# A change to a kernel

A Trainium2 kernel in raw Bass. Each change is traced through the code before it is run; then its result is given, and at the end why.

## The inputs

From the reference program:

~~~python
D_MODEL = 1024
BATCH = 1
SEQ = 1024
DEPTH = 2
DEC_BATCH = 8
DEC_SEQ = 8
PAST_LEN = 1024
PAGE_SIZE = 128
HEAD_DIM = 64
A_HEADS = 16
A_KV_HEADS = 4
A_GROUP = A_HEADS // A_KV_HEADS
A_WINDOW = 128
A_Q_W = A_HEADS * HEAD_DIM
A_KV_W = A_KV_HEADS * HEAD_DIM
A_QKV_WIDTH = A_Q_W + 2 * A_KV_W
B_SLOTS = 8
B_PATTERNS = ((128, 1), (512, 4), (2048, 16))
B_N_GROUPS = len(B_PATTERNS)
B_HEADS = B_N_GROUPS * B_SLOTS
B_MAX_WINDOW = max(w for w, _ in B_PATTERNS)
D_FF = -(-8 * D_MODEL // (3 * 256)) * 256
N_A_LAYERS = DEPTH // 2
N_B_LAYERS = DEPTH - N_A_LAYERS
BLOCK = 128
EPS = 1e-6
NEG = -1e30
kernel_name = 'yoco_swa_sink_dilated_decode_step'
_drawn_inputs = setup_inputs
def setup_inputs(seed: int = 0) -> dict:
    key = jax.random.key(seed)
    ks = jax.random.split(key, 18)
    wa = min(A_WINDOW, PAST_LEN)
    wb = min(B_MAX_WINDOW, PAST_LEN)
    def nrm(k, shape, scale=1.0):
        return scale * jax.random.normal(k, shape, jnp.float32)
    return {
        'x_prompt': nrm(ks[0], (BATCH, SEQ, D_MODEL)),
        'x_sample': nrm(ks[1], (DEC_BATCH, DEC_SEQ, D_MODEL)),
        'cache_a_k': nrm(ks[2], (N_A_LAYERS, DEC_BATCH, wa, A_KV_HEADS, HEAD_DIM)),
        'cache_a_v': nrm(ks[3], (N_A_LAYERS, DEC_BATCH, wa, A_KV_HEADS, HEAD_DIM)),
        'cache_b_k': nrm(ks[4], (DEC_BATCH, wb, B_SLOTS, HEAD_DIM)),
        'cache_b_v': nrm(ks[5], (DEC_BATCH, wb, B_SLOTS, HEAD_DIM)),
        'g_attn': 1.0 + nrm(ks[6], (DEPTH, D_MODEL), 0.05),
        'g_ffn': 1.0 + nrm(ks[7], (DEPTH, D_MODEL), 0.05),
        'w_qkv_a': nrm(ks[8], (N_A_LAYERS, D_MODEL, A_QKV_WIDTH), D_MODEL ** -0.5),
        'sinks_a': nrm(ks[9], (N_A_LAYERS, A_HEADS), 0.5),
        'w_o_a': nrm(ks[10], (N_A_LAYERS, A_Q_W, D_MODEL), A_Q_W ** -0.5),
        'g_kv': 1.0 + nrm(ks[11], (D_MODEL,), 0.05),
        'w_kv_s': nrm(ks[12], (D_MODEL, 2 * B_SLOTS * HEAD_DIM), D_MODEL ** -0.5),
        'w_q_b': nrm(ks[13], (N_B_LAYERS, D_MODEL, B_HEADS * HEAD_DIM), D_MODEL ** -0.5),
        'w_o_b': nrm(ks[14], (N_B_LAYERS, B_SLOTS * HEAD_DIM, D_MODEL), (B_SLOTS * HEAD_DIM) ** -0.5),
        'w_gate_up': nrm(ks[15], (DEPTH, D_MODEL, 2 * D_FF), D_MODEL ** -0.5),
        'w_down': nrm(ks[16], (DEPTH, D_FF, D_MODEL), D_FF ** -0.5),
        'g_final': 1.0 + nrm(ks[17], (D_MODEL,), 0.05),
    }
def setup_inputs(seed=0):
    import zlib
    import numpy as np
    out = dict(_drawn_inputs(seed))
    spreads = {}
    factors = {}
    for name, (base, spread) in spreads.items():
        noise = np.random.default_rng([zlib.crc32(name.encode()), seed]).standard_normal(out[name].shape)
        drawn = base * np.exp(spread * noise) if base else spread * noise
        out[name] = __import__('jax').numpy.asarray(drawn.astype(out[name].dtype))
    for name, factor in factors.items():
        out[name] = (out[name] * factor).astype(out[name].dtype)
    return out
~~~

## The kernel

This version passes the check below. Parts that the changes do not touch are left out, as marked.

~~~python
import numpy as np
import concourse.bass as bass
from concourse import mybir
from concourse.alu_op_type import AluOpType as ALU
F32 = mybir.dt.float32
F32R = mybir.dt.float32r
ACT = mybir.ActivationFunctionType
P = 128
DM = 1024
SEQ = 1024
NEWB, NEWT = 8, 8
NEW = NEWB * NEWT
TOK = SEQ + NEW
KT = DM // P
HD = 64
A_HEADS, A_KV, A_GRP = 16, 4, 4
# ... lines 17 to 24 left out
SCALE = HD ** -0.5
UNSCALE = 1.0 / SCALE
CH = ((0, 384), (384, 384), (768, TOK - 768))
MT = -(-TOK // P)
# ... lines 29 to 44 left out
class Plan:
    def __init__(self):
        self.first, self.groups, self.count, self.depth, self.order = {}, {}, {}, {}, []
# ... lines 48 to 56 left out
    def end(self, name):
        return self.first[name] + self.count[name]
    def next(self, name):
        at = self.order.index(name) + 1
# ... lines 61 to 63 left out
PLAN = Plan()
def program(nc, t):
    from contextlib import ExitStack
    ctx = ExitStack()
    with ctx:
        base = [16512]
        def at(name, shape, off, dt=F32):
            return nc.alloc_sbuf_tensor_at(name, shape, dt, offset=off)
# ... lines 72 to 76 left out
        XT = at("XT", [P, KT * TOK], take(KT * W4))
        o_xh, o_xl = take(KT * W4 + 256), take(KT * W4 + 256)
        XH = at("XH", [P, KT * TOK + 64], o_xh, F32R)
        XL = at("XL", [P, KT * TOK + 64], o_xl, F32R)
        o_raw, o_wh, o_wl = take(8192), take(8192), take(8192)
        RAW = at("RAW", [P, 2, KT * P], o_raw)
        WH = at("WH", [P, 2, KT * P], o_wh, F32R)
        WL = at("WL", [P, 2, KT * P], o_wl, F32R)
        IDN = at("IDN", [P, P], take(512))
# ... lines 86 to 93 left out
        SM = at("SM", [P, 96], take(384))
        R = base[0]
        assert R + 80000 <= 229344, R
        HH = at("HH", [P, FCH[0] * TOK], R, F32R)
        HL = at("HL", [P, FCH[0] * TOK], R + FCH[0] * W4, F32R)
        GT = at("GT", [P, TOK], R + 52224)
        HT = at("HT", [P, TOK], R + 56576)
        SQ = at("SQ", [P, 2, TOK], R + 60928)
        RB = at("RB", [P, TOK], R + 71680)
        SQS = at("SQS", [P, MT * P], R + 76032)
        YT = at("YT", [P, KT, TOK], R)
        QA = at("QA", [P, 2, SEQ], R)
        KA = at("KA", [P, 2 * TOK], R + 8192)
        VA = at("VA", [P, MT, 256], R + 16896)
# ... lines 108 to 124 stand in the diff
        KNB = at("KNB", [P, 4, NEW], R + 68608)
        VNB = at("VNB", [P, 512], R + 69632)
        VST = at("VST", [P, MT, 512], R)
        WH2 = at("WH2", [P, 2, KT * P], R + 18432, F32R)
        WL2 = at("WL2", [P, 2, KT * P], R + 26624, F32R)
        VG = [at("VG0", [P, 8, 512], o_xh), at("VG1", [P, 8, 512], o_xh + 16384)]
        KP = [at("KP4", [P, 4 * SEQ], o_xl), at("KP16", [P, 4 * SEQ], o_xl + 16384)]
        TAB = [at("TAB1", [P, 8, 256], o_raw), at("TAB4", [P, 8, 256], R), at("TAB16", [P, 8, P], R + 8192)]
        UST = [at("UST0", [P, UROW], o_xh + 32768), at("UST1", [P, UROW], o_xl + 32768)]
        KC = at("KC", [P, 2, 4, KEPT], R + 12288)
        VC = at("VC", [P, 2, 6, 512], R + 36864)
        SQN = at("SQN", [P, NG, 4, 32], o_xl)
        TSB = at("TSB", [P, R16 + R4 + R1], o_xl + 1536)
        TSN = at("TSN", [P, NG, NEW], R + 79872)
        TSW = at("TSW", [P, NG, 120], o_xl + 6144)
        PSB = at("PSB", [P, 2, SCOLS], o_xl + 7584)
        PTS = at("PTS", [P, 7, P], o_xl + 18336)
        OM = at("OM", [P, 512], o_xl + 21920)
        OS = at("OS", [P, P], o_xl + 34400)
        PNB = at("PNB", [P, KEPT + NEW], o_xl + 23968)
        MG = [at("MG0", [P, NG, UROW], o_xl + 27296), at("MG1", [P, NG, UROW], R)]
# ... lines 146 to 152 stand in the diff
            kc0 kc1 vc0 vc1 tsb sb_tab sb_stage sb_zero sb_s sb_ttr sb_exp sb_p sb_tr sb_evA sb_evD sb_pv sb_os sb_otr sb_oh sb_ol
            turn mg0 mg1 m_min m_d m_w m_sum m_c m_add m_om m_tr m_hi m_lo rows_out copies""".split()
        S = {n: ctx.enter_context(nc.semaphore("s_" + n)) for n in names}
        xin = [ctx.enter_context(nc.semaphore(f"s_xin{k}")) for k in range(KT)]
        block = ctx.enter_context(nc.Block())
        ds = bass.ds
        def bank_parts(j):
            return ((PS[:, 3 * j:3 * j + 2, 0:384], 0, 768), (PS[:, 3 * j + 2:3 * j + 3, 0:CH[2][1]], 768, CH[2][1]))
        def like(ap, j_cols):
            return ap.rearrange("p (c n) -> p c n", c=2 if j_cols == 768 else 1)
        def loop(eng, lo, hi, body):
            if hi - lo == 1:
                body(lo)
            elif hi > lo:
                with eng.Fori(lo, hi, 1) as i:
                    body(i)
        def groups_done(eng, name):
            for j in range(2):
                eng.wait_ge(S[f"free{j}"], PLAN.groups[name] + PLAN.count[name] // 2)
# ... lines 172 to 185 left out
        def store_u(sp, body0, dst, g, lo=0, hi=4):
# ... lines 187 to 197 left out
            loop(sp, lo, hi, body)
        def store_q(n, j, r):
            q = QB[:, n * SEQ:(n + 1) * SEQ].rearrange("p (r i) -> p r i", r=r)
            for c, w in ((0, 384), (1, 384), (2, 256)):
                src = PS[:, 3 * j + c, 0:w].rearrange("p (i r) -> p r i", r=r)
# ... lines 203 to 214 stand in the diff
            if g == 1:
                return lambda u, first: P if u < 4 else 256
            return lambda u, first: P
        def v_bank(which, m):
            return (6, 7, 0, 1, 2, 3, 4, 5)[(m + MT * (which == 2)) % 8]
        def v_phase(eng, s, which, dst, is_act):
            for m in range(0 if is_act else 1, MT, 2):
                if m == MT - 1:
                    eng.wait_ge(S["slab"], s + 2)
                else:
                    eng.wait_ge(S["vps"], (MT - 1) * which + m + 1)
                if is_act:
                    nc.scalar.activation(dst(m), PS[:, v_bank(which, m), 0:256], ACT.Copy, scale=RST[:, m:m + 1]).then_inc(S["vev_act"], 1)
# ... lines 228 to 234 left out
        def _(sp):
            def slab(s, j, nk, src):
                if not (isinstance(s, int) and s < 2):
                    sp.wait_ge(S["wh"], s - 1)
                    sp.wait_ge(S["wl"], s - 1)
                sp.dma_start(RAW[:, j, 0:nk * P], src).then_inc(S[f"raw{j}"], 16)
            def slabs(name, w, skip=0, upto=None):
                s0, n, nk = PLAN.first[name], PLAN.count[name], PLAN.depth[name]
                def pair(i):
                    for j in range(2):
                        src = w[2 * i + j] if isinstance(i, int) else w[ds(2 * i + j, 1)].rearrange("a p n -> (a p) n")
                        slab(s0 + 2 * i + j, j, nk, src)
                loop(sp, skip, n // 2 if upto is None else upto, pair)
            sp.dma_start(GAIN[:], t["gains"]).then_inc(S["gain"], 16)
            slabs("kA", t["w_kA"])
            for k in range(KT):
                sp.dma_start(XT[:, k * TOK:(k + 1) * TOK], t["xT"][k]).then_inc(xin[k], 16)
            sp.dma_start(IDN[:], t["ident"]).then_inc(S["const"], 16)
            slabs("vA", t["w_vA"])
            sp.dma_start(TABA[:], t["tabA"]).then_inc(S["tabA"], 16)
            sp.dma_start(SINK[:], t["sinks"]).then_inc(S["tabA"], 16)
# ... lines 256 to 264 stand in the diff
            for k in range(KT):
                sp.wait_ge(S["ohi"], k + 1)
                sp.wait_ge(S["olo"], k + 1)
                sp.dma_start(XT[:, k * TOK:(k + 1) * TOK], t["xT"][k]).then_inc(xin[k], 16)
            slabs("oA", t["w_oA"], 1)
# ... lines 270 to 276 left out
            sp.wait_ge(S["wl"], PLAN.end("qB"))
            sp.dma_start(TAB[0][:], t["tabB1"]).then_inc(S["tab1"], 16)
            sp.wait_ge(S["slab"], PLAN.end("qB"))
            sp.wait_ge(S["vst_out"], 32)
            vrow = t["bv"]
            sp.dma_start(VG[0][:], vrow[0:SEQ].rearrange("(n p) d -> p n d", p=P)).then_inc(S["vg0"], 16)
# ... lines 283 to 313 left out
            def merge_load(b, j):
                src = t["u"][:, ds(b * P, P), :].rearrange("g p d -> p g d")
# ... lines 316 to 347 left out
        def _(pool):
# ... lines 349 to 352 left out
            def scale(name, gain, lo=0, hi=None):
# ... lines 354 to 379 left out
            groups_done(pool, "kA")
            ka = KA[:].rearrange("p (a n) -> p a n", a=2)
            pool.dma_start(t["akT"], ka[:, :, SEQ - P:TOK]).then_inc(S["rows_out"], 16)
            pool.wait_ge(S["vev_act"], 5)
            pool.wait_ge(S["vev_dve"], 4)
            pool.dma_start(t["avN"][0:P], VA[:, 7, :]).then_inc(S["rows_out"], 16)
            pool.dma_start(t["avN"][P:P + NEW], VA[0:NEW, 8, :]).then_inc(S["rows_out"], 16)
# ... lines 387 to 398 stand in the diff
            for c in range(len(FCH)):
                scale(f"gu0{c}", 1)
            scale("kB", 2)
            scale("vB", 2)
            scale("qB", 3, 0, 1)
            groups_done(pool, "kB")
# ... lines 405 to 408 left out
            pool.dma_start(t["bv"][0:SEQ].rearrange("(n p) d -> p n d", p=P), VST[:, 0:8, :]).then_inc(S["vst_out"], 16)
            pool.dma_start(t["bv"][SEQ:TOK], VST[0:NEW, 8, :]).then_inc(S["vst_out"], 16)
# ... lines 411 to 417 left out
            def reorder(p, x):
                r = PATTERNS[1 + x][1]
                nc.gpsimd.tensor_copy(KP[x][:, ds(p * SEQ, SEQ)].rearrange("p (r i) -> p r i", r=r),
                                      KB[:, ds(p * SEQ, SEQ)].rearrange("p (i r) -> p r i", r=r)).then_inc(S["kperm"], 1)
# ... lines 422 to 431 left out
            pool.wait_ge(S["slab"], PLAN.end("qB"))
# ... lines 433 to 439 left out
            def sample(b, first, merged=None):
# ... lines 441 to 444 left out
                for kk in range(2):
                    src = QNB[64 * kk:64 * kk + 64, :, ds(b * NEWT, NEWT)]
                    dst = SQN[64 * kk:64 * kk + 64, :, :, 8 * kk:8 * kk + 8].rearrange("p g a n -> p (g a) n")
                    nc.gpsimd.tensor_copy(dst, src).then_inc(S["sb_stage"], 1)
# ... lines 449 to 482 left out
        def _(act):
            def split_hi(name, x, j, to=WH, after=2):
# ... lines 485 to 491 left out
                nc.scalar.copy(to[:, j, 0:nk * P], RAW[:, j, 0:nk * P]).then_inc(S["wh"], 1)
            def t_phase(name, evac, prefetch=True):
                s0, n = PLAN.first[name], PLAN.count[name]
                def pair(i, last=False):
                    for j in range(2):
                        if not last:
                            split_hi(name, 2 * i + j + 2, j)
                        elif prefetch and PLAN.next(name):
                            split_hi(PLAN.next(name), j, j)
                        if evac:
                            evac(i, j, s0 + 2 * i + j)
                loop(act, 0, n // 2 - 1, pair)
                pair(n // 2 - 1, True)
# ... lines 505 to 507 left out
            def squares(norm, k, j):
# ... lines 509 to 511 left out
                nc.scalar.activation(SQ[:, j, :], XT[:, ds(k * TOK, TOK)], ACT.Square).then_inc(S["sq"], 1)
            def high(k):
                nc.scalar.copy(XH[:, ds(k * TOK, TOK)], XT[:, ds(k * TOK, TOK)]).then_inc(S["xh"], 1)
            def after_o(norm, name):
                act.wait_ge(S["slab"], PLAN.end(name))
                for k in range(KT - 1):
                    high(k)
                act.wait_ge(S["free1"], PLAN.groups[name] + KT // 2)
                high(KT - 1)
                squares(norm, KT - 1, 1)
            def roots(norm, columns=False):
                for c, (a, w) in enumerate(CH):
                    act.wait_ge(S["sums"], PLAN_S[norm] + c + 1)
                    nc.scalar.activation(RB[:, a:a + w], PS[:, 6 + c % 2, 0:w], ACT.Sqrt, bias=EPSB[:],
                                         scale=1.0 / DM).then_inc(S["std"], 1)
                if columns:
                    act.wait_ge(S["sums"], PLAN_S[norm] + 4)
                    nc.scalar.activation(STD[:], PS[:, 7, 0:MT], ACT.Sqrt, bias=EPSB[:], scale=1.0 / DM).then_inc(S["std"], 1)
# ... lines 530 to 532 left out
                high(k)
                squares(0, k, k % 2)
            act.wait_ge(S["eps"], 1)
            roots(0, True)
            t_phase("kA", None)
# ... lines 538 to 575 stand in the diff
                    act.wait_ge(S["ttr"], U + 1)
                    for kk in range(2):
                        h = 2 * u + kk
                        ins = nc.scalar.activation(SB[:, u % 4, kk, 0:w], SB[:, u % 4, kk, 0:w], ACT.Exp,
                                                   bias=SM[:, h:h + 1], scale=-1.0, accum_out=SM[:, 16 + h:17 + h])
                    ins.then_inc(S["exp"], 1)
                def evac(i, u, w):
# ... lines 583 to 586 left out
                    nc.scalar.copy(PT[:, 1, 0:2 * w], PS[:, 3, 0:2 * w]).then_inc(S["pev1"], 1)
# ... lines 588 to 601 left out
                loop(act, 1 + peel, n_bodies, lambda i: body(i, i - 1))
                body(n_bodies, n_bodies - 1, cur=False)
            act.wait_ge(S["tsa"], 32)
            for b in range(NEWB):
# ... lines 606 to 620 stand in the diff
                def evac(i, j, s):
                    k = 2 * i + j
                    if not split and isinstance(k, int) and k == KT - 1:
                        return
                    act.wait_ge(S[f"free{j}"], PLAN.groups[name] + i + 1)
# ... lines 626 to 629 left out
            t_phase("oA", evac_sq(1, "oA"))
            after_o(1, "oA")
            roots(1)
            act.wait_ge(S["rows_out"], 48)
            def ffn(l):
                for c, nf in enumerate(FCH):
                    h0, fill0 = PLAN_H[l][c], PLAN.groups[f"gu{l}{c}"]
                    def evac_gu(i, j, s, h0=h0, fill0=fill0):
# ... lines 638 to 640 left out
                        else:
                            act.wait_ge(S["free1"], fill0 + i + 1)
                            nc.scalar.copy(HH[:, ds(i * TOK, TOK)], HT[:]).then_inc(S["hh"], 1)
                    t_phase(f"gu{l}{c}", evac_gu)
                    if c == len(FCH) - 1:
                        t_phase(f"dn{l}{c}", evac_sq(2 + 2 * l, f"dn{l}{c}", split=l == 0))
                        if l == 1:
                            act.wait_ge(S["free1"], PLAN.groups[f"dn{l}{c}"] + KT // 2)
# ... lines 649 to 662 left out
            act.wait_ge(S["slab"], PLAN.end("qB"))
            for g in range(NG):
                attention(32 * g, 4, int(g == 0), widths_b(g), None)
            def sample(b, j):
                act.wait_ge(S["sb_ttr"], 4 * b + 4)
                nc.scalar.activation(PSB[:, j, :], PSB[:, j, :], ACT.Exp, bias=SM[:, 3:4], scale=-1.0,
                                     accum_out=SM[:, 8:9]).then_inc(S["sb_exp"], 1)
# ... lines 670 to 677 left out
            def sample_out(b):
# ... lines 679 to 683 left out
                for kk in range(2):
                    src = PS[64 * kk:64 * kk + 64, 2, 0:P].rearrange("p (a n) -> p a n", a=4)[:, :, 8 * kk:8 * kk + 8]
# ... lines 686 to 722 left out
        def _(dve):
# ... lines 724 to 727 left out
            def t_phase(name, evac, prefetch=True, peel=False):
                s0, n, nk = PLAN.first[name], PLAN.count[name], PLAN.depth[name]
                def pair(i, last=False):
                    for j in range(2):
                        s = s0 + 2 * i + j
                        if not last:
                            split_lo(s + 2, j, nk)
                        elif prefetch and PLAN.next_depth(name):
                            split_lo(s + 2, j, PLAN.next_depth(name))
                        if evac:
                            evac(i, j, s)
                if peel:
                    pair(0)
                loop(dve, int(peel), n // 2 - 1, pair)
                pair(n // 2 - 1, True)
# ... lines 743 to 793 left out
            def attention(units0, n_bodies, peel, widths, table, loaded, init, stats, stats_read, norm, extra):
                first_of_all = lambda i: i == 0 and units0 == 0
                def scores(i, u, w):
# ... lines 797 to 804 left out
                    for kk in range(2):
                        h = 2 * u + kk
                        ins = nc.vector.tensor_tensor_reduce(
                            out=SB[:, u % 4, kk, 0:w], in0=PS[:, u % 2, kk * w:(kk + 1) * w], in1=table(u, kk, w),
                            scale=-SCALE, scalar=init(h), op0=ALU.add, op1=ALU.min, accum_out=SM[:, h:h + 1])
# ... lines 810 to 838 left out
                loop(dve, 1 + peel, n_bodies, lambda i: body(i, i - 1))
                body(n_bodies, n_bodies - 1, cur=False)
            def queries_a(s):
                j = s % 2
                dve.wait_ge(S["slab"], PLAN.first["qA"] + s + 1)
                for off, w in ((0, 384), (384, 384), (768, 256)):
# ... lines 845 to 908 stand in the diff
            nc.vector.reciprocal(SM[:, 48:56], SM[:, 40:48]).then_inc(S["sa_p"], 1)
            dve.wait_ge(S["sa_p"], 2)
            nc.vector.tensor_tensor(PSA[:], PSA[:], SM[:, 48:56].unsqueeze(2).to_broadcast([P, NEWB, 192]),
# ... lines 912 to 922 stand in the diff
            def add_residual(n, j, s, reloaded=False):
                dve.wait_ge(S["slab"], s + 1)
                if reloaded:
                    for k in (n,) if isinstance(n, int) else range(2, KT):
                        dve.wait_ge(xin[k], 32)
                for ps, off, w in bank_parts(j):
                    x = like(XT[:, ds(n * TOK + off, w)], w)
# ... lines 930 to 942 left out
            def after_o(norm, name):
                dve.wait_ge(S["slab"], PLAN.end(name))
# ... lines 945 to 955 left out
            def ffn(l):
                for c, nf in enumerate(FCH):
                    h0, fill0 = PLAN_H[l][c], PLAN.groups[f"gu{l}{c}"]
                    def evac_gu(i, j, s, h0=h0, fill0=fill0):
                        dve.wait_ge(S["slab"], s + 1)
# ... lines 961 to 1025 left out
            def sample(b, j):
# ... lines 1027 to 1032 left out
                for bank, c0, w, tab, off in segs:
                    nc.vector.tensor_tensor_reduce(out=PSB[:, j, off:off + w], in0=PS[:, bank, c0:c0 + w], in1=tab,
                                                   scale=-SCALE, scalar=1e38 if n == 0 else SM[:, n - 1:n], op0=ALU.add,
# ... lines 1036 to 1068 left out
            def sums(b, j):
# ... lines 1070 to 1091 left out
            def sample_out(b):
                for kk in range(2):
                    dve.wait_ge(S["sb_oh"], 2 * b + kk + 1)
                    src = PS[64 * kk:64 * kk + 64, 2, 0:P].rearrange("p (a n) -> p a n", a=4)[:, :, 8 * kk:8 * kk + 8]
# ... lines 1096 to 1133 left out
        def _(pe):
            mm = nc.tensor.matmul
            def tiles(x, first=0):
                return lambda k, a, n: x[:, (k + first) * TOK + a:(k + first) * TOK + a + n]
            def slab(s, j, nk, hi, lo, fill, operand):
                pe.wait_ge(S["wl"], s + 1)
                if not (isinstance(fill, int) and fill == 0):
                    pe.wait_ge(S[f"free{j}"], fill)
                for k in range(nk):
                    if operand:
                        operand(k)
                    for n, (w, x) in enumerate(((WH, hi), (WH, lo), (WL, hi))):
                        for c, (a, width) in enumerate(CH):
                            ins = mm(PS[:, 3 * j + c, 0:width], w[:, j, k * P:(k + 1) * P], x(k, a, width),
                                     start=(k == 0 and n == 0), stop=(k == nk - 1 and n == 2))
                ins.then_inc(S["slab"], 1)
            def t_phase(name, hi, lo, operand, norm=None, columns=False):
                s0, n, nk, g0 = PLAN.first[name], PLAN.count[name], PLAN.depth[name], PLAN.groups[name]
                def pair(i):
                    for j in range(2):
                        slab(s0 + 2 * i + j, j, nk, hi, lo, g0 + i, operand)
                        if norm is not None and isinstance(i, int) and i + j == 0:
                            sums(norm, columns)
                if norm is not None:
                    pair(0)
                loop(pe, 0 if norm is None else 1, n // 2, pair)
            def sums(norm, columns=False):
# ... lines 1161 to 1195 left out
            XHT, XLT = tiles(XH), tiles(XL)
# ... lines 1197 to 1253 left out
            def dense_a(s, k):
                j, first = s % 2, PLAN.first["qA"]
                if k == 0:
                    pe.wait_ge(S["wl"], first + s + 1)
                for n, (w, x) in enumerate(((WH, XH), (WH, XL), (WL, XH))):
                    for c, (a, width) in enumerate(CH):
                        if k == 0 and n == 0 and s:
                            if c < 2:
                                pe.wait_ge(S["qev"], 3 * (s - 1) + c + 1)
                            else:
                                pe.wait_ge(S[f"free{1 - j}"], PLAN.groups["qA"] + (s - 1) // 2 + 1)
                        ins = mm(PS[:, c, 0:width], w[:, j, k * P:(k + 1) * P], x[:, k * TOK + a:k * TOK + a + width],
# ... lines 1266 to 1283 stand in the diff
                for kk in range(2):
                    for c in range(w // P):
# ... lines 1286 to 1349 stand in the diff
                    norm = 1 + 2 * l if c == 0 else None
                    t_phase(f"gu{l}{c}", XHT, XLT, xn_ready(norm) if c == 0 else None, norm)
                    t_phase(f"dn{l}{c}", tiles(HH), tiles(HL), lambda k: pe.wait_ge(S["hx"], h0 + k + 1))
            ffn(0)
            t_phase("kB", XHT, XLT, xn_ready(2), 2, True)
# ... lines 1355 to 1357 left out
            t_phase("qB", XHT, XLT, None)
            groups_done(pe, "qB")
            def keys_b(g):
                src = KB if g == 0 else KP[g - 1]
# ... lines 1362 to 1474 left out
def host_tables():
# ... lines 1476 to 1493 left out
    new = (w >= 0) & (w < 8) & (dn >= 0)
# ... lines 1495 to 1513 left out
def kernel(**inputs):
# ... lines 1515 to 1571 left out
    new = lambda z: z[P:].reshape(NEWB, NEWT, A_KV, HD)
# ... lines 1573 to 1576 left out
~~~

## The check

Each version is built for the chip and then run in the instruction-level simulator with its race detector on. The run must end, and the outputs must be finite and agree with the reference within bounds. A version can fail by a data race, a semaphore race, a deadlock, NaN or inf, wrong values, a read of memory that it has not written, or a refusal by the build. The simulator fills memory that was never written with NaN and refuses most reads of bytes that still belong to an earlier tile. The race detector takes semaphore waits and drains, with what follows from them, as order. Queue order serves between TensorE's matmuls and transposes, except in the row-tile case below; on another engine it does not order a compute instruction's write after an earlier compute instruction's read, whatever the distance. It also counts as data races, when nothing orders them, two engines on one PSUM bank and 32-partition quadrant, reads included; two matmuls from different row tiles of one tiling mode into one bank and quadrant; and two Pool instructions in which different Q7 cores both read or both write the same 16 partitions, the cores being counted from each operand's start partition. A wait on an engine's compute instruction covers its earlier compute instructions. Most reads of SBUF or PSUM bytes last written under another tensor's name are refused, padding included.

## Change 1, to the kernel above

~~~diff
--- before.py
+++ after.py
@@ -108,17 +108,17 @@
         TABA = at("TABA", [P, 16, 256], R + 26112)
         QNA = at("QNA", [P, 8, NEW], R + 42496)
         QNS = at("QNS", [P, 2, NEWB, 32], R + 44544)
-        SA = at("SA", [P, 4, 2, 260], R + 46592)
-        PA = at("PA", [P, 2, 512], R + 54912)
+        SA = at("SA", [P, 6, 2, 260], R + 46592)
+        PA = at("PA", [P, 2, 512], R + 59072)
         STG = at("STG", [P, 16, P], R + 71680)
         SB = at("SB", [P, 4, 2, 256], o_wh)
         PT = at("PT", [P, 2, 512], o_wl)
         KCA = at("KCA", [P, NEWB, 2, P], R + 26112)
-        VCA = at("VCA", [P, NEWB, 256], R + 59008)
+        VCA = at("VCA", [P, NEWB, 256], R + 63168)
         PSA = at("PSA", [P, NEWB, 192], R + 46592)
-        PTA = at("PTA", [P, NEWB, P], R + 54912)
+        PTA = at("PTA", [P, NEWB, P], R + 59072)
         PTN = at("PTN", [P, NEWB, P], R + 34304)
-        TSA = at("TSA", [P, P + 120], R + 67200)
+        TSA = at("TSA", [P, P + 120], R + 76032)
         QB = at("QB", [P, 12 * SEQ], R)
         KB = at("KB", [P, 4 * SEQ], R + 49152)
         QNB = at("QNB", [P, 12, NEW], R + 65536)
@@ -146,7 +146,7 @@
         PS = ctx.enter_context(nc.psum_tensor("PS", [P, 8, 512], F32))
         names = """raw0 raw1 wh wl slab free0 free1 vps vev_act vev_dve const ones gain pad
             sq sqs sums std rb eps xh xn silu gt yg yp yt yout scaled hh hx
-            qev a_score a_ttr a_exp a_rl a_norm a_tr a_pev0 a_pev1 a_pv a_out ohi olo xre
+            qev a_free a_score a_ttr a_exp a_rl a_norm a_tr a_pev0 a_pev1 a_pv a_out ohi olo xre
             stage clear score ttr exp tr pev0 pev1 pv stat onorm0 onorm1
             tabA nsink tab1 tab4 tab16 kperm vnew vst_out vg0 vg1 ust0 ust1
             cA tsa sa_q sa_s sa_ttr sa_exp sa_es sa_p sa_tr sa_evA sa_evD sa_pv sa_out sa_outlo
@@ -203,12 +203,13 @@
                 rb = RB[:, 384 * c:384 * c + w].rearrange("p (i r) -> p r i", r=r)
                 nc.vector.tensor_tensor(q[:, :, 384 * c // r:(384 * c + w) // r], src, rb, ALU.mult)
             nc.vector.tensor_tensor(QNB[:, n, :], PS[:, 3 * j + 2, 256:320], RB[:, SEQ:TOK], ALU.mult).then_inc(S[f"free{j}"], 1)
-        UNITS = 64
-        TR_LAG, PV_LAG_A = 3, 4
+        STEPS = 32
+        TR_LAG, PV_LAG_A = 2, 3
         def width_a(U):
             return P if U % 8 == 0 else 256
-        def split_at(U, at):
-            return 2 + U // 8 if U % 8 == at and U < 64 else None
+        def split_at(s, at):
+            return 2 + s // 4 if s % 4 == at and s < STEPS else None
+        OUT_AT = {25: (0, 1), 26: (2, 3), 27: (4,), 28: (5,), 31: (6,), 34: (7,)}
         def widths_b(g):
             if g == 0:
                 return lambda u, first: P if first and u < 4 else 256
@@ -256,9 +257,10 @@
             slabs("qA", t["w_qA"])
             sp.wait_ge(S["sqs"], KT)
             sp.dma_start(VCA[:], t["av_in"].rearrange("b k d -> k b d")).then_inc(S["cA"], 16)
+            sp.wait_ge(S["sums"], 4)
             sp.dma_start(TSA[:], t["tabSA"]).then_inc(S["tsa"], 16)
             sp.dma_start(SINKS[:, 0:1], t["sinkS"]).then_inc(S["tsa"], 16)
-            sp.wait_ge(S["a_ttr"], UNITS // 2)
+            sp.wait_ge(S["a_ttr"], STEPS)
             for a in range(2):
                 sp.dma_start(KCA[:, :, a, :], t["ak_in"].rearrange("b (a p) k -> a p b k", a=2)[a]).then_inc(S["cA"], 16)
             slabs("oA", t["w_oA"], 0, 1)
@@ -387,12 +389,12 @@
             for x in (2, 3):
                 scale_one("qA", x, 0)
             def weigh(U):
-                w, b = width_a(U), U % 4
+                w, b = width_a(U), U % 6
                 pool.wait_ge(S["a_rl"], U + 1)
                 p = SA[:, b, :, 256 - w:256]
-                nc.gpsimd.tensor_tensor(p, p, SM[:, 16 + 2 * b:18 + 2 * b].unsqueeze(2).to_broadcast([P, 2, w]),
+                nc.gpsimd.tensor_tensor(p, p, SM[:, 24 + 2 * b:26 + 2 * b].unsqueeze(2).to_broadcast([P, 2, w]),
                                         ALU.mult).then_inc(S["a_norm"], 1)
-            for U in range(UNITS):
+            for U in range(2 * STEPS):
                 weigh(U)
                 if U % 8 == 5 and U // 8 < 4:
                     scale_one("qA", 4 + U // 8, 0)
@@ -538,38 +540,45 @@
             act.wait_ge(S["rb"], 4)
             v_phase(act, PLAN.first["vA"], 0, lambda m: VA[:, m, :], True)
             start("qA")
-            def split_a(U):
-                x = split_at(U, 1)
+            def split_a(s):
+                x = split_at(s, 0)
                 if x is not None:
                     split_hi(*(("qA", x, x % 2) if x < 8 else ("oA", x - 8, x % 2)))
             def exp_a(U):
-                w, b = width_a(U), U % 4
+                w, b = width_a(U), U % 6
                 act.wait_ge(S["a_ttr"], U + 1)
                 for kk in range(2):
                     h = 2 * b + kk
                     ins = nc.scalar.activation(SA[:, b, kk, 256 - w:257], SA[:, b, kk, 256 - w:257], ACT.Exp,
-                                               bias=SM[:, h:h + 1], scale=-1.0, accum_out=SM[:, 8 + h:9 + h])
+                                               bias=SM[:, h:h + 1], scale=-1.0, accum_out=SM[:, 12 + h:13 + h])
                 ins.then_inc(S["a_exp"], 1)
-            def probs_a(V):
-                act.wait_ge(S["a_tr"], V + 1)
-                if V >= 2:
-                    act.wait_ge(S["a_pv"], V - 1)
-                w = width_a(V)
-                nc.scalar.copy(PA[:, 1, 0:2 * w], PS[:, 5, 0:2 * w]).then_inc(S["a_pev1"], 1)
+            def probs_a(p):
+                act.wait_ge(S["a_tr"], 2 * p + 2)
+                if p:
+                    act.wait_ge(S["a_pv"], p)
+                nc.scalar.copy(PA[:, 1, :], PS[:, 5, :]).then_inc(S["a_pev1"], 1)
             def out_a(n):
-                act.wait_ge(S["a_pv"], 4 * n + 4)
+                act.wait_ge(S["a_pv"], 2 * n + 2)
                 at = (n // 2) * TOK + 512 * (n % 2)
                 nc.scalar.copy(XT[:, at:at + 512], PS[:, 6 + n % 2, :]).then_inc(S["a_out"], 1)
-            for U in range(UNITS + PV_LAG_A):
-                V = U - TR_LAG
-                if 0 <= V < UNITS and V % 2 == 1:
-                    probs_a(V)
-                if U < UNITS:
-                    exp_a(U)
-                split_a(U)
-                V = U - PV_LAG_A
-                if V >= 0 and V % 4 == 3:
-                    out_a(V // 4)
+            def out_hi(k):
+                if k < KT - 1:
+                    act.wait_ge(S["a_free"], k + 1)
+                else:
+                    act.wait_ge(S["slab"], PLAN.end("qA"))
+                act.wait_ge(S["a_out"], 2 * k + 2)
+                nc.scalar.copy(XH[:, k * TOK:k * TOK + SEQ], XT[:, k * TOK:k * TOK + SEQ]).then_inc(S["ohi"], 1)
+            for s in range(STEPS + PV_LAG_A):
+                if s < STEPS:
+                    exp_a(2 * s)
+                    exp_a(2 * s + 1)
+                if 0 <= s - TR_LAG < STEPS:
+                    probs_a(s - TR_LAG)
+                if s >= PV_LAG_A and (s - PV_LAG_A) % 2 == 1:
+                    out_a((s - PV_LAG_A) // 2)
+                split_a(s)
+                for k in OUT_AT.get(s, ()):
+                    out_hi(k)
             def attention(units0, n_bodies, peel, widths, finish):
                 def exp_unit(i, u, w):
                     U = units0 + 8 * i + u
@@ -606,15 +615,14 @@
                 act.wait_ge(S["sa_ttr"], 2 * b + 2)
                 nc.scalar.activation(PSA[:, b, :], PSA[:, b, :], ACT.Exp, bias=SM[:, b:b + 1], scale=-1.0,
                                      accum_out=SM[:, 16 + b:17 + b]).then_inc(S["sa_exp"], 1)
-                nc.scalar.copy(XH[:, b * TOK:b * TOK + SEQ], XT[:, b * TOK:b * TOK + SEQ]).then_inc(S["ohi"], 1)
             nc.scalar.activation(SM[:, 32:40], SM[:, 0:8], ACT.Exp, bias=SINKS[:, 0:1]).then_inc(S["sa_es"], 1)
             for q in range(2):
                 act.wait_ge(S["sa_tr"], q + 1)
-                nc.scalar.copy(PTA[:, 4 * q:4 * q + 4, :], PS[:, 2 + q, :].rearrange("p (b n) -> p b n", b=4)).then_inc(S["sa_evA"], 1)
+                nc.scalar.copy(PTA[:, 4 * q:4 * q + 4, :], PS[:, (2, 5)[q], :].rearrange("p (b n) -> p b n", b=4)).then_inc(S["sa_evA"], 1)
             for a in range(2):
                 act.wait_ge(S["sa_pv"], a + 1)
                 for kk in range(2):
-                    src = PS[64 * kk:64 * kk + 64, 6 + a, :].rearrange("p (b k g i) -> p k g b i", b=8, k=2, g=4)[:, kk]
+                    src = PS[64 * kk:64 * kk + 64, (2, 5)[a], :].rearrange("p (b k g i) -> p k g b i", b=8, k=2, g=4)[:, kk]
                     dst = XH[64 * kk:64 * kk + 64, 0:KT * TOK].rearrange("p (k n) -> p k n", k=KT)[:, 4 * a:4 * a + 4, SEQ:TOK]
                     nc.scalar.copy(dst.rearrange("p g (b i) -> p g b i", b=8), src).then_inc(S["sa_out"], 1)
             def evac_sq(norm, name, split=False):
@@ -845,64 +853,78 @@
                     times_rms(QA[:, j, off:off + w], 0, off, w).then_inc(S["qev"], 1)
                 times_rms(QNA[:, s, :], 0, SEQ, NEW).then_inc(S[f"free{j}"], 1)
             def scores_a(U):
-                w, b, u = width_a(U), U % 4, U // 8
-                dve.wait_ge(S["a_score"], U + 1)
-                if U >= 4:
-                    dve.wait_ge(S["a_tr"], U - 3)
+                w, b, u = width_a(U), U % 6, U // 8
+                dve.wait_ge(S["a_score"], U // 2 + 1)
+                if U >= 6:
+                    dve.wait_ge(S["a_tr"], U - 5)
                 nc.vector.tensor_copy(SA[:, b, :, 256:257], NSINK[:, 2 * u:2 * u + 2].unsqueeze(2))
                 dve.sem_inc(S["turn"], 1)
+                e = 256 * (U % 2) + 256
                 for kk in range(2):
                     h = 2 * b + kk
                     ins = nc.vector.tensor_tensor_reduce(
-                        out=SA[:, b, kk, 256 - w:256], in0=PS[:, 3 + kk, 256 - w:256], in1=TABA[:, 2 * u + kk, 256 - w:256],
+                        out=SA[:, b, kk, 256 - w:256], in0=PS[:, 3 + kk, e - w:e], in1=TABA[:, 2 * u + kk, 256 - w:256],
                         scale=-SCALE, scalar=NSINK[:, 2 * u + kk:2 * u + kk + 1], op0=ALU.add, op1=ALU.min,
                         accum_out=SM[:, h:h + 1])
                 ins.then_inc(S["a_ttr"], 1)
-            def sums_a(V):
-                b = V % 4
-                dve.wait_ge(S["a_exp"], V + 1)
-                nc.vector.reciprocal(SM[:, 16 + 2 * b:18 + 2 * b], SM[:, 8 + 2 * b:10 + 2 * b]).then_inc(S["a_rl"], 1)
-            def probs_a(V):
-                dve.wait_ge(S["a_tr"], V + 1)
-                if V >= 2:
-                    dve.wait_ge(S["a_pv"], V - 1)
-                w = width_a(V)
+            def sums_a(U):
+                b = U % 6
+                dve.wait_ge(S["a_exp"], U + 1)
+                nc.vector.reciprocal(SM[:, 24 + 2 * b:26 + 2 * b], SM[:, 12 + 2 * b:14 + 2 * b]).then_inc(S["a_rl"], 1)
+            def probs_a(p):
+                dve.wait_ge(S["a_tr"], 2 * p + 1)
+                if p:
+                    dve.wait_ge(S["a_pv"], p)
+                w = width_a(2 * p)
                 nc.vector.tensor_copy(PA[:, 0, 0:2 * w], PS[:, 5, 0:2 * w]).then_inc(S["a_pev0"], 1)
+            def out_lo(k):
+                dve.wait_ge(S["ohi"], k + 1)
+                nc.vector.tensor_tensor(XL[:, k * TOK:k * TOK + SEQ], XT[:, k * TOK:k * TOK + SEQ],
+                                        XH[:, k * TOK:k * TOK + SEQ].bitcast(F32), ALU.subtract).then_inc(S["olo"], 1)
+            def queries_new():
+                for a in range(2):
+                    nc.vector.tensor_copy(QNS[:, a].rearrange("p b (g i) -> p b g i", g=4),
+                                          QNA[:, 4 * a:4 * a + 4, :].rearrange("p g (b i) -> p b g i", b=NEWB)).then_inc(S["sa_q"], 1)
             dve.wait_ge(S["tabA"], 32)
             nc.vector.tensor_scalar(NSINK[:], SINK[:], -1.0, None, ALU.mult).then_inc(S["nsink"], 1)
             dve.wait_ge(S["nsink"], 1)
-            for U in range(UNITS + PV_LAG_A):
-                if U % 8 == 0 and U < UNITS:
-                    queries_a(U // 8)
-                V = U - TR_LAG
-                if 0 <= V < UNITS and V % 2 == 0:
-                    probs_a(V)
-                if U < UNITS:
-                    scores_a(U)
-                if 0 < U <= UNITS:
-                    sums_a(U - 1)
-                x = split_at(U, 2)
+            for s in range(STEPS + PV_LAG_A):
+                if s % 4 == 0 and s < STEPS:
+                    queries_a(s // 4)
+                dense = s < STEPS - 4
+                if not dense and 0 <= s - TR_LAG < STEPS:
+                    probs_a(s - TR_LAG)
+                if 0 < s <= STEPS:
+                    sums_a(2 * s - 1)
+                if s < STEPS:
+                    scores_a(2 * s)
+                    scores_a(2 * s + 1)
+                if dense and s >= TR_LAG:
+                    probs_a(s - TR_LAG)
+                if s < STEPS:
+                    sums_a(2 * s)
+                x = split_at(s, 1)
                 if x is not None:
                     split_lo(PLAN.first["qA"] + x, x % 2, KT)
+                if s == STEPS - 4:
+                    queries_new()
+                for k in OUT_AT.get(s - 1, ()):
+                    out_lo(k)
             dve.wait_ge(S["tsa"], 32)
             nc.vector.tensor_scalar(SINKS[:, 1:2], SINKS[:, 0:1], -1.0, None, ALU.mult).then_inc(S["nsink"], 1)
             dve.wait_ge(S["nsink"], 2)
-            for a in range(2):
-                nc.vector.tensor_copy(QNS[:, a].rearrange("p b (g i) -> p b g i", g=4),
-                                      QNA[:, 4 * a:4 * a + 4, :].rearrange("p g (b i) -> p b g i", b=NEWB)).then_inc(S["sa_q"], 1)
             for b in range(NEWB):
                 dve.wait_ge(S["sa_s"], b + 1)
-                nc.vector.tensor_tensor_reduce(out=PSA[:, b, 0:P], in0=PS[:, b % 2, 0:P], in1=TSA[:, 0:P], scale=-SCALE,
+                nc.vector.tensor_tensor_reduce(out=PSA[:, b, 0:P], in0=PS[:, 6 + b % 2, 0:P], in1=TSA[:, 0:P], scale=-SCALE,
                                                scalar=SINKS[:, 1:2], op0=ALU.add, op1=ALU.min,
                                                accum_out=SM[:, 8 + b:9 + b]).then_inc(S["sa_ttr"], 1)
                 dve.wait_ge(S["sa_ttr"], 2 * b + 1)
                 w0 = P + 56 - 8 * b
-                nc.vector.tensor_tensor_reduce(out=PSA[:, b, P:192], in0=PS[:, b % 2, P:192], in1=TSA[:, w0:w0 + 64],
+                nc.vector.tensor_tensor_reduce(out=PSA[:, b, P:192], in0=PS[:, 6 + b % 2, P:192], in1=TSA[:, w0:w0 + 64],
                                                scale=-SCALE, scalar=SM[:, 8 + b:9 + b], op0=ALU.add, op1=ALU.min,
                                                accum_out=SM[:, b:b + 1]).then_inc(S["sa_ttr"], 1)
-                dve.wait_ge(S["ohi"], b + 1)
-                nc.vector.tensor_tensor(XL[:, b * TOK:b * TOK + SEQ], XT[:, b * TOK:b * TOK + SEQ],
-                                        XH[:, b * TOK:b * TOK + SEQ].bitcast(F32), ALU.subtract).then_inc(S["olo"], 1)
+                if b == 1:
+                    out_lo(KT - 1)
             dve.wait_ge(S["sa_es"], 1)
             nc.vector.tensor_tensor(SM[:, 40:48], SM[:, 16:24], SM[:, 32:40], ALU.add).then_inc(S["sa_p"], 1)
             dve.wait_ge(S["sa_p"], 1)
@@ -912,11 +934,11 @@
                                     ALU.mult).then_inc(S["sa_p"], 1)
             for q in range(2):
                 dve.wait_ge(S["sa_tr"], 3 + q)
-                nc.vector.tensor_copy(PTN[0:64, 4 * q:4 * q + 4, :], PS[0:64, 4 + q, :].rearrange("p (b n) -> p b n", b=4)).then_inc(S["sa_evD"], 1)
+                nc.vector.tensor_copy(PTN[0:64, 4 * q:4 * q + 4, :], PS[0:64, 6 + q, :].rearrange("p (b n) -> p b n", b=4)).then_inc(S["sa_evD"], 1)
             for a in range(2):
                 for kk in range(2):
                     dve.wait_ge(S["sa_out"], 2 * a + kk + 1)
-                    src = PS[64 * kk:64 * kk + 64, 6 + a, :].rearrange("p (b k g i) -> p k g b i", b=8, k=2, g=4)[:, kk]
+                    src = PS[64 * kk:64 * kk + 64, (2, 5)[a], :].rearrange("p (b k g i) -> p k g b i", b=8, k=2, g=4)[:, kk]
                     xh, xl = (X[64 * kk:64 * kk + 64, 0:KT * TOK].rearrange("p (k n) -> p k n", k=KT)[:, 4 * a:4 * a + 4, SEQ:TOK]
                               .rearrange("p g (b i) -> p g b i", b=8) for X in (XH, XL))
                     nc.vector.tensor_tensor(xl, src, xh.bitcast(F32), ALU.subtract).then_inc(S["sa_outlo"], 1)
@@ -1266,18 +1288,22 @@
                                  start=(k == 0 and n == 0), stop=(k == KT - 1 and n == 2))
                 if k == KT - 1:
                     ins.then_inc(S["slab"], 1)
-            def scores_a(U):
-                w, u, i = width_a(U), U // 8, U % 8
-                pe.wait_ge(S["qev"], 3 * u + min(i // 3, 2) + 1)
-                if U:
-                    pe.wait_ge(S["a_ttr"], U)
-                at = (u // 4) * TOK + (i + 1) * P - w
-                for kk in range(2):
-                    r = slice(64 * kk, 64 * kk + 64)
-                    ins = mm(PS[:, 3 + kk, 256 - w:256], QA[r, u % 2, i * P:(i + 1) * P], KA[r, at:at + w], start=True, stop=True)
+                elif s == KT - 1:
+                    ins.then_inc(S["a_free"], 1)
+            def scores_a(s):
+                u = s // 4
+                pe.wait_ge(S["qev"], 3 * u + min((2 * s % 8 + 1) // 3, 2) + 1)
+                if s:
+                    pe.wait_ge(S["a_ttr"], 2 * s)
+                for U in (2 * s, 2 * s + 1):
+                    w, i = width_a(U), U % 8
+                    at, e = (u // 4) * TOK + (i + 1) * P - w, 256 * (U % 2) + 256
+                    for kk in range(2):
+                        r = slice(64 * kk, 64 * kk + 64)
+                        ins = mm(PS[:, 3 + kk, e - w:e], QA[r, u % 2, i * P:(i + 1) * P], KA[r, at:at + w], start=True, stop=True)
                 ins.then_inc(S["a_score"], 1)
             def transposes_a(V):
-                w, b = width_a(V), V % 4
+                w, b, p = width_a(V), V % 6, V // 2
                 pe.wait_ge(S["a_norm"], V + 1)
                 if V:
                     pe.wait_ge(S[f"a_pev{(V - 1) % 2}"], (V - 1) // 2 + 1)
@@ -1286,64 +1312,108 @@
                         o = kk * w + c * P
                         ins = nc.tensor.transpose(PS[:, 5, o:o + P], SA[:, b, kk, 256 - w + c * P:256 - w + (c + 1) * P], IDN[:])
                 ins.then_inc(S["a_tr"], 1)
-            def values_a(V):
-                w, u, i, n = width_a(V), V // 8, V % 8, V // 4
-                pe.wait_ge(S[f"a_pev{V % 2}"], V // 2 + 1)
-                if V % 4 == 0 and n >= 2:
+            def values_a(p):
+                u, n = p // 4, p // 2
+                for x in range(2):
+                    pe.wait_ge(S[f"a_pev{x}"], p + 1)
+                if p % 2 == 0 and n >= 2:
                     pe.wait_ge(S["a_out"], n - 1)
-                m = i + 1 - w // P
-                for c in range(w // P):
-                    for kk in range(2):
-                        d = (2 * (u // 4) + kk) * HD
-                        ins = mm(PS[64 * kk:64 * kk + 64, 6 + n % 2, (V % 4) * P:(V % 4 + 1) * P], VA[:, m + c, d:d + HD],
-                                 PA[:, V % 2, kk * w + c * P:kk * w + (c + 1) * P], start=(c == 0), stop=(c == w // P - 1))
+                for V in (2 * p, 2 * p + 1):
+                    w, i = width_a(V), V % 8
+                    m = i + 1 - w // P
+                    for c in range(w // P):
+                        for kk in range(2):
+                            d = (2 * (u // 4) + kk) * HD
+                            ins = mm(PS[64 * kk:64 * kk + 64, 6 + n % 2, (V % 4) * P:(V % 4 + 1) * P], VA[:, m + c, d:d + HD],
+                                     PA[:, V % 2, kk * w + c * P:kk * w + (c + 1) * P], start=(c == 0), stop=(c == w // P - 1))
                 ins.then_inc(S["a_pv"], 1)
             pe.wait_ge(S["vev_act"], 3)
             pe.wait_ge(S["vev_dve"], 2)
             for k in range(KT):
                 dense_a(0, k)
             v_read(1)
-            for U in range(UNITS + PV_LAG_A):
-                if 0 <= U - TR_LAG < UNITS:
-                    transposes_a(U - TR_LAG)
-                if 0 <= U - PV_LAG_A:
-                    values_a(U - PV_LAG_A)
-                if U < UNITS:
-                    scores_a(U)
-                if U < UNITS - 8:
-                    dense_a(U // 8 + 1, U % 8)
-            pe.wait_ge(S["cA"], 48)
-            pe.wait_ge(S["sa_q"], 2)
-            for b in range(NEWB):
+            for s in range(STEPS + PV_LAG_A):
+                dense, p = s < STEPS - 4, s - TR_LAG
+                if not dense and p < STEPS:
+                    transposes_a(2 * p)
+                if s >= PV_LAG_A:
+                    values_a(s - PV_LAG_A)
+                if s < STEPS:
+                    scores_a(s)
+                if dense:
+                    dense_a(s // 4 + 1, 2 * (s % 4))
+                    if p >= 0:
+                        transposes_a(2 * p)
+                    dense_a(s // 4 + 1, 2 * (s % 4) + 1)
+                if 0 <= p < STEPS:
+                    transposes_a(2 * p + 1)
+            def sample_scores_a(b):
                 if b >= 2:
                     pe.wait_ge(S["sa_ttr"], 2 * b - 2)
                 for a in range(2):
                     for kk in range(2):
                         r, o = slice(64 * kk, 64 * kk + 64), 32 * (2 * a + kk)
                         q = QNS[r, a, b, :]
-                        mm(PS[o:o + 32, b % 2, 0:P], q, KCA[r, b, a, :], start=True, stop=True)
-                        ins = mm(PS[o:o + 32, b % 2, P:192], q, KA[r, a * TOK + SEQ:(a + 1) * TOK], start=True, stop=True)
+                        mm(PS[o:o + 32, 6 + b % 2, 0:P], q, KCA[r, b, a, :], start=True, stop=True)
+                        ins = mm(PS[o:o + 32, 6 + b % 2, P:192], q, KA[r, a * TOK + SEQ:(a + 1) * TOK], start=True, stop=True)
                 ins.then_inc(S["sa_s"], 1)
-            pe.wait_ge(S["sa_p"], 3)
-            for q in range(2):
-                for b in range(4):
-                    ins = nc.tensor.transpose(PS[:, 2 + q, b * P:(b + 1) * P], PSA[:, 4 * q + b, 0:P], IDN[:])
-                ins.then_inc(S["sa_tr"], 1)
-            for q in range(2):
-                for b in range(4):
-                    ins = nc.tensor.transpose(PS[0:64, 4 + q, b * P:(b + 1) * P], PSA[:, 4 * q + b, P:192], IDN[:])
-                ins.then_inc(S["sa_tr"], 1)
-            pe.wait_ge(S["sa_evA"], 2)
-            pe.wait_ge(S["sa_evD"], 2)
+            def sample_transposes_a(new):
+                pe.wait_ge(S["sa_p"], 3)
+                for q in range(2):
+                    for b in range(4):
+                        if new:
+                            ins = nc.tensor.transpose(PS[0:64, 6 + q, b * P:(b + 1) * P], PSA[:, 4 * q + b, P:192], IDN[:])
+                        else:
+                            ins = nc.tensor.transpose(PS[:, (2, 5)[q], b * P:(b + 1) * P], PSA[:, 4 * q + b, 0:P], IDN[:])
+                    ins.then_inc(S["sa_tr"], 1)
+            def sample_values_a():
+                pe.wait_ge(S["sa_evA"], 2)
+                pe.wait_ge(S["sa_evD"], 2)
+                for a in range(2):
+                    for b in range(NEWB):
+                        mm(PS[:, (2, 5)[a], b * 64:(b + 1) * 64], VCA[:, b, a * P:(a + 1) * P], PTA[:, b, a * 64:(a + 1) * 64],
+                           start=(b == 0), stop=False)
+                for a in range(2):
+                    for b in range(NEWB):
+                        ins = mm(PS[:, (2, 5)[a], b * 64:(b + 1) * 64], VA[0:NEW, 8, a * P:(a + 1) * P],
+                                 PTN[0:NEW, b, a * 64:(a + 1) * 64], start=False, stop=(b == NEWB - 1))
+                    ins.then_inc(S["sa_pv"], 1)
+            def dense_o(j, k, chunks):
+                for n, (w, x) in enumerate(((WH, XH), (WH, XL), (WL, XH))):
+                    for c in chunks:
+                        a, width = CH[c]
+                        ins = mm(PS[:, 3 * j + c, 0:width], w[:, j, k * P:(k + 1) * P], x[:, k * TOK + a:k * TOK + a + width],
+                                 start=(k == 0 and n == 0), stop=(k == KT - 1 and n == 2))
+                return ins
+            groups_done(pe, "qA")
+            pe.wait_ge(S["a_ttr"], 2 * STEPS)
+            pe.wait_ge(S["cA"], 48)
+            pe.wait_ge(S["sa_q"], 2)
             pe.wait_ge(S["a_out"], 16)
-            for a in range(2):
-                for b in range(NEWB):
-                    o = PS[:, 6 + a, b * 64:(b + 1) * 64]
-                    mm(o, VCA[:, b, a * P:(a + 1) * P], PTA[:, b, a * 64:(a + 1) * 64], start=True, stop=False)
-                    ins = mm(o, VA[0:NEW, 8, a * P:(a + 1) * P], PTN[0:NEW, b, a * 64:(a + 1) * 64], start=False, stop=True)
-                ins.then_inc(S["sa_pv"], 1)
+            sample_scores_a(0)
+            sample_scores_a(1)
+            for j in range(2):
+                pe.wait_ge(S["wl"], PLAN.first["oA"] + j + 1)
+                for k in range(KT):
+                    at = KT * j + k
+                    if 2 <= at < 8:
+                        sample_scores_a(at)
+                    if at in (11, 12):
+                        sample_transposes_a(at == 12)
+                    if at == 15:
+                        sample_values_a()
+                    if j == 0:
+                        pe.wait_ge(S["olo"], k + 1)
+                    dense_o(j, k, (0, 1))
             pe.wait_ge(S["sa_outlo"], 4)
-            t_phase("oA", XHT, XLT, lambda k: pe.wait_ge(S["olo"], k + 1))
+            for j in range(2):
+                for k in range(KT):
+                    ins = dense_o(j, k, (2,))
+                ins.then_inc(S["slab"], 1)
+            def rest_o(i):
+                for j in range(2):
+                    slab(PLAN.first["oA"] + 2 * i + j, j, KT, XHT, XLT, PLAN.groups["oA"] + i, None)
+            loop(pe, 1, 4, rest_o)
             def ffn(l):
                 for c, nf in enumerate(FCH):
                     h0 = PLAN_H[l][c]
~~~

### Trace

1. Hunks in order.
- Layout: SA goes from 4 to 6 slots; PA, VCA, TSA, PTA move.
- Names: `a_free` is added.
- Constants: 32 steps of two units, lags 2 and 3, OUT_AT.
- SP: `sums` ≥ 4 before TSA; KCA waits `a_ttr` ≥ 32.
- Pool: slot U%6, reciprocals at SM[24:36].
- ACT: exp pairs, `probs_a(p)`, `out_hi(k)` inside the loop; sample banks (2,5).
- DVE: score halves of banks 3/4, `out_lo`, `queries_new` at s=28; sample banks 6/7.
- PE: paired scores and values, `a_free`, sample work woven into oA pair 0, values restructured, chunk 2 deferred, `rest_o`.

2. Layout bytes. SA is 6·2·260·4 = 12480, from 46592 to 59072. PA takes 4096, to 63168. VCA takes 8192, to 71360, below RB at 71680. TSA takes 992 at 76032, where RB ends. PSA (6144) lies inside SA, PTA exactly on PA, and QNS ends at 46592. All lie below R+80000.

3. New overlaps. TSA lies on the first 992 bytes of SQS. `sp.wait_ge(S["sums"], 4)` follows the column sums, the last sum of norm 0, so SQS is finished with. The norm 1 writes of SQS follow the oA slabs, and those follow `sa_outlo`, hence every TSA read. The SQS padding columns start 4352 bytes in and are untouched. The SQS accumulation lines are left out. PA and VCA overlap SQ (60928 to 69632): VCA waits `sqs` ≥ 8, and PA is first written after `a_tr`, downstream of RB. STG overlaps TSA, but it overlaps RB too, and its use is in left-out later code.

4. SM. Minima are 0..11, sums 12..23, reciprocals 24..35. For reuse, unit U ≥ 6 waits `a_tr` ≥ U-5, so unit U-6 is transposed, which implies its exp, reciprocal and weigh. U=6 needs `a_tr` 1; U=63 needs 58. ACT writes SM[12+h] after `a_ttr` U+1, also behind that wait. `sums_a(2s-1)` comes after `scores_a(2s-1)` of the previous step, so its reciprocal slot is free. The sample phase rewrites 0..23 and 32..39 only after PE passed `a_out` 16, which implies all units.

5. Banks 3/4. Units 2s and 2s+1 take columns 0..255 and 256..511; width 128 occurs only at U%8==0, columns 128..255. The second start clears written-bits, not data (Trainium skill, PSUM page), and neither group accumulates afterwards. PE waits `a_ttr` ≥ 2s and DVE waits `a_score` ≥ U//2+1: U=0 and 1 need 1, U=63 needs 32. Each bank has a single row tile. Query chunks: i=1→1, 3→2, 5→2, 7→3 `qev`, which cover 256, 512, 768 and 1024 columns.

6. Bank 5 and PA. Transpose 2p waits `a_pev1` ≥ p; 2p+1 waits `a_pev0` ≥ p+1. DVE copies on `a_tr` 2p+1, ACT on 2p+2, so no two engines meet. Both copies wait `a_pv` ≥ p before overwriting PA; `values_a(p)` waits both at p+1. Banks 6/7: n ≥ 2 waits `a_out` ≥ n-1, and `out_a(n)` waits `a_pv` 2n+2. ACT reaches n=15 at s=34.

7. Can the dense loop deadlock? Take s=10. PE: values(7) needs the step-9 copies; scores need `a_ttr` 20, from DVE step 9; transposes(16) need `sums_a(16)`, DVE step 8, and `a_pev1` 8, ACT step 9. DVE: scores 20 and 21 need `a_tr` 15 and 16, the end of PE step 9; probs(8) needs `a_tr` 17, PE step 10. PE then does transposes(17) with `a_norm` 18 (DVE step 9) and `a_pev0` 9. ACT probs(8) follows. No cycle. At s=0 and 1 nothing is transposed.

8. The switch at s=28. PE does transposes(52) first, needing `sums_a(52)` from DVE step 26 and `a_pev1` 26 from ACT step 27; then values(25), then scores needing `qev` 22. DVE does queries_a(7) first, on the slab finished in PE step 27, then probs(26) with `a_pv` 26 from values(25). It moves. At s=33 p=31 is handled on all three; at s=34 values(31).

9. Weights. x=2+s//4 is split on ACT at s%4==0 and on DVE at s%4==1. x=2 at s=0 follows dense 0; x=8 at s=24 needs dense 6 (PE step 23); x=9 at s=28 needs dense 7 (step 27). `dense_a(2)` starts at step 4, after DVE step 1. Pool scales x=4 after weigh(5), whose reciprocal is at DVE step 3, and RAW needs the x=2 split at step 1. x=7 after weigh(29), DVE step 15, needs the x=5 split at 13. It holds. The wait inside split_hi is left out.

10. XH overwritten early? `out_hi(k)` waits `a_free` k+1, set by the last matmul of `dense_a(7,k)`: k=0,1 in PE step 24, used at ACT 25; k=6 in step 27, used at 31. `a_out` 2k+2 is needed: 4 at s=25 with 11 done; 10 at s=27 with 12; 12 at 28 with 13; 14 at 31 with 14; 16 at 34 with 16. `out_lo` follows `ohi`; k=7 falls outside the DVE loop (s-1 ≤ 33) and is done at b==1. The XT reload waits both.

11. Is `queries_new` a same-engine read of fresh writes? QNA[:,7] is written by queries_a(7) in the same step. `qev` 22 does not cover it. But `sums_a(56)` precedes and waits `a_exp` 57; ACT waited `a_ttr` 57, a DVE instruction after the QNA write. Ordered by semaphore.

12. Sample weave. PE waits qA frees, `a_ttr` 64, `cA` 48, `sa_q`, `a_out` 16. Scores 0 and 1 precede oA; scores b=2..7 wait `sa_ttr` 2b-2. The `olo` 8 wait at k=7 depends on DVE b=1, whose scores were issued first. At 11, `sa_p` 3 needs all eight sample scores: issued by at=7. Transposes go to 2 and 5 (freed by `groups_done` and `a_pev` 32), the new ones to 6 and 7 after the last ttr. `sa_tr` 1,2 then 3,4 match the readers. PTN overlays TABA after its last reads.

13. Values. b=0 with start clears the whole bank over four quadrants; b=1..7 without start find clear bits and overwrite; the second loop adds. The PSUM page gives exactly that rule. The a=0 readers start after bank 2's last write, while PE goes on in bank 5. ACT and DVE on one bank are in different partition halves.

14. Deferred chunk 2. Chunks 0 and 1 read columns 0..767, never the tail at 1024..1087 being written. After `sa_outlo` 4 the chunk 2 matmuls go to banks 2 and 5 with their own start, and `slab` rises twice in order. WH/WL slots stay until then, provided the split waits on `slab`. `rest_o` covers pairs 1 to 3 with wl and free counts as `t_phase` computes them.

15. Weighing. No fault was found. The riskiest new access is the early write of XH under the dense reads, closed by `act.wait_ge(S["a_free"], k + 1)`; next is the QNA read, closed by `a_exp` 57. What remains is in left-out lines (SQS accumulation, split waits). The forecast is a pass.

Verdict before the run: it passes the check (chance of passing: 85 in 100).

### Result

The version passed the check. It also gave the right result on a Trainium2 chip.

## Why change 1 passed

A near version failed with a data race:

~~~text
RaceCondition: Single-core race (core 0)
READ(XT_49) without proper synchronization with prior op WRITE(XT_49) which is Activation instruction #212, but this READ is only synchronized with Activation instructions through #211.
Prior Instruction I-2453 : ACT TensorCopy wait:S[s_a_pv]>=28 out=[dt.float32@XT_49_set+7040:[[8704, 128], [1, 512]]] in=[dt.float32@PS_set+3584:[[4096, 128], [1, 512]]]  update:S[s_a_out]++1
Current Instruction I-2464 : ACT TensorCopy wait:S[s_a_free]>=7 out=[dt.float32r@XH_50_set+6528:[[8768, 128], [1, 1024]]] in=[dt.float32@XT_49_set+6528:[[8704, 128], [1, 1024]]]  update:S[s_ohi]++1
~~~

From that version to this one:

~~~diff
--- before.py
+++ after.py
@@ -567,4 +567,5 @@
                 else:
                     act.wait_ge(S["slab"], PLAN.end("qA"))
+                act.wait_ge(S["a_out"], 2 * k + 2)
                 nc.scalar.copy(XH[:, k * TOK:k * TOK + SEQ], XT[:, k * TOK:k * TOK + SEQ]).then_inc(S["ohi"], 1)
             for s in range(STEPS + PV_LAG_A):
~~~

The place that could most easily break is `out_hi(k)`. ACT reads `XT[:, k * TOK:k * TOK + SEQ]`, which ACT itself wrote in `out_a(2k)` and `out_a(2k+1)`. The VectorE skill page says that program order does not make a same-engine read-after-write safe and reports a stale ScalarE case. The message applies the same rule.

`act.wait_ge(S["a_out"], 2 * k + 2)` keeps it right. Without it, the near version fails at k=6. The writer waits `s_a_pv>=28`, so it is `out_a(13)`, writing at 6·1088+512 = 7040. The reader waits `s_a_free>=7` and starts at 6528. `a_free` says that PE has finished with XH; it says nothing of `out_a(13)`.

By the printed loops, `out_a(13)` runs at s=30 and `out_hi(6)` at s=31. The newest ACT work observed by then comes through `probs_a(29)`: it waits `a_tr` 60, and that transpose chain needs `a_pev1` 29 from `probs_a(28)`, the copy issued just before `out_a(13)`. That is likely instruction #211. For k=5 the same chain at s=28 reaches `probs_a(25)` at s=27, later than `out_a(11)` at s=26, so it was covered. For k=7, `out_a(15)` is issued in the same step, so it would likely race as well (not run).

The trace in hindsight. The forecast was right. Step 10 holds the deciding wait: it recounts `a_out` correctly (16 needed at s=34, 14 at s=31). It uses the counts only to show that the wait can be met, and never says that the wait orders ACT's read of XT after ACT's own write. Step 15 likewise closes its riskiest access with `a_free`, which the near version also had when it raced. Steps 3, 9 and 14 rested in part on left-out lines: the SQS accumulation and the waits of the splits. The simulator pass settles those doubts for the checker, and the chip result was right as well.

To carry over. When a change moves a copy next to an earlier instruction of the same ACT queue that wrote its source, look for a wait on that writer's own semaphore, or another wait or a drain from which its completion follows; a wait that frees the destination need not order the source.
